# A change to a kernel

A Trainium2 kernel in Tile. Each change is traced through the code before it is run; then its result is given, and at the end why.

## The inputs

From the reference program:

~~~python
D_MODEL = 1024
BATCH = 1
SEQ = 512
DEPTH = 2
N_MIXERS = 2
N_GDN_LAYERS = (DEPTH + N_MIXERS - 1) // N_MIXERS
N_MLA_LAYERS = DEPTH // N_MIXERS
GDN_HEADS = 8
GDN_HEAD_DIM = 128
GDN_KEY_DIM = GDN_HEADS * GDN_HEAD_DIM
GDN_VALUE_DIM = GDN_HEADS * GDN_HEAD_DIM
GDN_CONV = 4
GDN_CHUNK = 64
GDN_IN = 2 * GDN_KEY_DIM + 2 * GDN_VALUE_DIM + 2 * GDN_HEADS
MLA_HEADS = 8
MLA_NOPE = 128
MLA_ROPE = 64
MLA_V = 128
MLA_Q_RANK = 384
MLA_KV_RANK = 256
MLA_IN = MLA_Q_RANK + MLA_KV_RANK + MLA_ROPE
ROPE_THETA = 10000.0
Q_BLOCK = 128
D_FF = ((8 * D_MODEL + 3 * 256 - 1) // (3 * 256)) * 256
N_MOD = 6
EPS = 1e-6
DEPTH_2 = 1
RET_HEADS = 4
RET_QK_DIM = 128
RET_V_DIM = 256
RET_CHUNK = 128
ATTN_Q_HEADS = 16
ATTN_KV_HEADS = 2
ATTN_HEAD_DIM = 64
WINDOW = 128
ATTN_BLOCK = 128
D_FF_2 = -(-8 * D_MODEL // (3 * 256)) * 256
RET_QK = RET_HEADS * RET_QK_DIM
RET_V = RET_HEADS * RET_V_DIM
ATTN_Q = ATTN_Q_HEADS * ATTN_HEAD_DIM
ATTN_KV = ATTN_KV_HEADS * ATTN_HEAD_DIM
def setup_inputs(seed=0):
    out = dict(first_inputs(seed))
    for name, value in second_inputs(seed + 1).items():
        if name != "x":
            out[name + "_2"] = value
    return out
def setup_inputs(seed=0):
    import zlib
    import numpy as np
    out = dict(_drawn_inputs(seed))
    spreads = {}
    factors = {'gdn_norm_g': 3.941,
     'mla_q_norm_g': 8.0,
     'mla_kv_norm_g': 7.739,
     'ln1_g_2': 3.765,
     'b_in_2': 2.796,
     'ret_norm_g_2': 8.0,
     'attn_sinks_2': 64.0,
     'ln2_g_2': 12.15,
     'lnf_g_2': 7.718}
    for name, (base, spread) in spreads.items():
        noise = np.random.default_rng([zlib.crc32(name.encode()), seed]).standard_normal(out[name].shape)
        drawn = base * np.exp(spread * noise) if base else spread * noise
        out[name] = __import__('jax').numpy.asarray(drawn.astype(out[name].dtype))
    for name, factor in factors.items():
        out[name] = (out[name] * factor).astype(out[name].dtype)
    return out
~~~

## The kernel

This version passes the check below. Parts that the changes do not touch are left out, as marked.

~~~python
import itertools
import math
from contextlib import ExitStack, nullcontext
import numpy as np
import concourse.bacc as bacc
import concourse.bass as bass
import concourse.tile as tile
from concourse import mybir
from concourse.bass_utils import run_bass_kernel_spmd
F32 = mybir.dt.float32
F32R = mybir.dt.float32r
I32 = mybir.dt.int32
# ... lines 13 to 16 left out
P = 128
T = 512
D = 1024
# ... lines 20 to 26 left out
def shape_constants():
# ... lines 28 to 33 left out
    for s in (32,):
        same = (i[:, None] // (2 * s)) == (i[None, :] // (2 * s))
        low = ((i[:, None] // s) % 2 == 1) & ((i[None, :] // s) % 2 == 0)
        sq.append((same & low) * 1.0)
# ... lines 38 to 93 left out
    def __init__(self, ap, lo=0, hi=None):
        self.ap, self.lo, self.hi = ap, lo, ap.shape[2] if hi is None else hi
# ... lines 96 to 106 left out
def mm3(nc, ps, whi, wlo, hhi, hlo, first, last):
    nc.tensor.matmul(ps, whi, hhi, start=first, stop=False)
    nc.tensor.matmul(ps, whi, hlo, start=False, stop=False)
    nc.tensor.matmul(ps, wlo, hhi, start=False, stop=last)
class Loom:
    def __init__(self):
        self.t = 0.0
    def run(self, chains, filler, side=None, every=4):
        at = {g: self.t for g in chains}
        count, tries = 0, 0
        while at:
            ready = [g for g in at if at[g] <= self.t]
            for g in ready:
# ... lines 120 to 127 left out
            if ready:
# ... lines 129 to 147 left out
class Norm:
    late = False
    def __init__(self, net, gain, shift=None, pre=None, fresh=None):
        self.net, self.gain, self.shift, self.pre = net, gain, shift, pre
        self.scales = [1.0] if pre is None else [1.0, pre]
        self.acc = [net.nm.tile([P, T], F32, name=f"acc{i}", bufs=1) for i in range(len(self.scales))]
        self.last = [None] * len(self.scales)
        self.h = ([], [])
    def add(self, n, half=None):
# ... lines 157 to 159 left out
        for i, s in enumerate(self.scales):
            sc = s if isinstance(s, float) else s[:, n:n + 1]
            if n == 0:
                nc.scalar.activation(self.acc[i][:, cols], x, AF.Square, scale=sc)
                continue
            sq = net.nm.tile([P, T], F32, name="sq", bufs=3)[:, cols]
            nc.scalar.activation(sq, x, AF.Square, scale=sc)
# ... lines 167 to 172 left out
        ps = net.s("ssps")
# ... lines 174 to 180 left out
    def steps(self, half):
# ... lines 182 to 184 left out
        ps = self.sums(half)
# ... lines 186 to 188 left out
        for k in range(KD):
# ... lines 190 to 195 left out
            t = net.nm.tile([P, T // 2], F32, name="nt", bufs=4)
            nc.vector.scalar_tensor_tensor(t, x, self.gain[:, k:k + 1], rb[0], op0=ALU.mult, op1=ALU.mult)
            if k % 2:
                nc.scalar.activation(t, t, AF.Identity, bias=self.shift[:, k:k + 1])
                net.split(hi, lo, t, pool=True)
# ... lines 201 to 216 left out
        out = []
        for r in rs:
            dg = net.nm.tile([P, 2, P], F32, name="dg")
            for c in range(2):
                nc.vector.tensor_scalar(dg[:, c, :], net.ident, r[:, c:c + 1], None, op0=ALU.mult)
            ps = net.s("bcps")
            nc.tensor.matmul(ps[:, 0:256], net.ones, dg.rearrange("p c t -> p (c t)"), start=True, stop=True)
            out.append((r, ps[:, 0:256]))
        return out
class LateNorm(Norm):
    late = True
    def __init__(self, net, gain, pre=None):
        super().__init__(net, gain, None, pre)
        self.row = net.nm.tile([P, T], F32, name="nrow", bufs=1)
        self.col = net.cst.tile([P, NC4], F32, name="ncol" if pre is None else "ncol2")
    def add(self, n, half=None):
        super().add(n, half)
        net, nc = self.net, self.net.nc
        cols = slice(0, T) if half is None else HALF[half]
        if len(self.h[0]) == n:
            hi, lo = net.hpair(n)
            self.h[0].append(hi)
            self.h[1].append(lo)
        x, g, hi, lo = net.xT[n][:, cols], self.gain[:, n:n + 1], self.h[0][n][:, cols], self.h[1][n][:, cols]
        nc.scalar.activation(hi, x, AF.Copy, scale=g)
        nc.vector.scalar_tensor_tensor(lo, x, g, hi.bitcast(F32), op0=ALU.mult, op1=ALU.subtract)
    def steps(self, half):
        net, nc = self.net, self.net.nc
        cols, ns = HALF[half], len(self.scales)
        ps = self.sums(half)
        yield 0.86 * ns, 6 if ns == 1 else 12
        out = self.rows(ps)
        nc.vector.tensor_copy(self.col[:, 2 * half:2 * half + 2], out[0][0])
        nc.scalar.copy(self.row[:, cols], out[0][1])
        yield 0.43 * ns, 0
        if self.pre is not None:
            for k in range(KD):
                x = net.xT[k][:, cols]
                nc.vector.scalar_tensor_tensor(x, x, self.pre[:, k:k + 1], out[1][1], op0=ALU.mult, op1=ALU.mult)
class Net:
    def __init__(self, tc, I, es):
        self.tc, self.nc, self.I, self.es = tc, tc.nc, I, es
        self.cst = self.pool("cst", 1, es)
        self.sm = self.pool("sm", 4, es)
        self.adp = self.pool("adp", 1, es)
        self.hp = self.pool("hp", 8, es)
        self.xp = self.pool("xp", KD, es)
        self.pp = self.pool("pp", 3, es, space=PSUM)
        self.sp = self.pool("sp", 5, es, space=PSUM)
        self.wide, self.turn, self.lopool, self.quick, self.behind = False, 0, False, False, None
        es.enter_context(tc.manual_schedule(engines={mybir.EngineType.PE}))
    def pool(self, name, bufs, es, **k):
        if k.get("space") is None:
            k["reuse_waits"] = "tile"
# ... lines 271 to 277 stand in the diff
                r = next(gen, END)
            if r is END:
                return
            yield r
    def x(self, name="x"):
        return self.xp.tile([P, T], F32, name=name, tag="x")
    def ps(self, name="ps"):
        if self.wide:
            return self.s(name)
        return self.bank(name)
    def bank(self, name):
        return self.pp.tile([P, T], F32, name=name, tag="pp")
    def s(self, name="sps"):
        self.turn += 1
        if self.wide and self.turn % 8 < 3:
            return self.bank(name)
        return self.sp.tile([P, T], F32, name=name, tag="sp")
    def constants(self):
        nc, I, cst = self.nc, self.I, self.cst
        self.ones = cst.tile([P, P + 232], F32, name="ones")[:, 0:P]
        nc.vector.memset(self.ones, 1.0)
        self.sq = cst.tile([P, 3, P], F32, name="c_sq")
        self.ident, self.triu, self.mneg_up = (self.sq[:, i, :] for i in range(3))
        col = cst.tile([P, 2], F32, name="c_col")
        nc.scalar.dma_start(col, I["c_col"])
        self.invf, self.ropesign = col[:, 0:1], col[:, 1:2]
    def W(self, name, layer=0):
        return Weight(self.I[name][layer])
    def start(self, pool, small, ab, specs):
        nc, I, sm = self.nc, self.I, self.sm
        xs, xt = [], []
        for k in range(0, KD, 2):
            xt.append(pool.tile([P, 2, T], F32, name="xt", bufs=4))
            nc.sync.dma_start(xt[-1], I["xT"][:, k:k + 2, :])
            xs.extend(xt[-1][:, i, :] for i in range(2))
        vec = self.cst.tile([P, NCOL], F32, name="columns")
        self.crow = self.cst.tile([P, D], F32, name="crow")
        nc.sync.dma_start(self.sq[:, 0, :], I["c_sq"][:, 0, :])
        nc.sync.dma_start(self.crow, I["c"].broadcast_to([P, D]))
        nc.sync.dma_start(vec, I["columns"])
        self.v, at = {}, 0
        for key, _, n in COLUMNS:
            self.v[key] = vec[:, at:at + n]
            at += n
        self.adab, self.bin = self.v["adab"], self.v["bin"]
        with self.tc.high_priority(offset=1000):
            acc = pool.tile([P, 2, T], F32, name="xacc")
            for k in range(NC4):
                sq = acc if k == 0 else pool.tile([P, 2, T], F32, name="xsq", bufs=3)
                if k < NC4 - 1:
                    nc.scalar.activation(sq, xt[k], AF.Square)
                else:
                    nc.vector.tensor_tensor(sq[:, 0, :], xt[k][:, 0, :], xt[k][:, 0, :], op=ALU.mult)
                    nc.scalar.activation(sq[:, 1, :], xt[k][:, 1, :], AF.Square)
# ... lines 332 to 345 left out
            for c in range(NC4):
                if c % 2:
                    lasta = nc.scalar.activation(dg[:, c, :], self.ident, AF.Copy, scale=rs[:, c:c + 1])
# ... lines 349 to 353 left out
            nc.scalar.copy(row, ps)
# ... lines 355 to 365 left out
        raw = self.cst.tile([P, 2, KD], F32, name="modraw")
        g = self.cst.tile([P, KD], F32, name="gm00")
        h, ws = ([], []), []
        nf = len(specs)
        order = ["w", 0, "w", 1, 2, "w", 3, "w", 4, 5, 6, 7]
        def load(k):
            ws.append([pool.tile([P, D], F32, name="adaw", bufs=8) for _ in range(2)])
            for v, t in enumerate(ws[-1]):
                nc.sync.dma_start(t, I["ada_w"][0, 8 * v + k])
        def reduce(k):
            for v, t in enumerate(ws[k]):
                nc.vector.tensor_tensor_reduce(t, t, self.crow, 1.0, 0.0, ALU.mult, ALU.add, raw[:, v, k:k + 1])
        def columns(k):
            nc.vector.tensor_tensor(self.mod[:, 0, 0:2, k], raw[:, :, k], self.adab[:, 0:16].rearrange("p (v k) -> p v k", v=2)[:, :, k], op=ALU.add)
# ... lines 380 to 382 left out
        def upper(k):
# ... lines 384 to 386 left out
            nc.scalar.activation(hi, xs[k], AF.Identity, scale=g[:, k:k + 1], bias=self.mod[:, 0, 0, k:k + 1])
            nc.scalar.activation(xs[k], xs[k], AF.Identity, scale=g[:, k:k + 1], bias=self.mod[:, 0, 0, k:k + 1])
        def lower(k):
            (nc.gpsimd if k in [1, 3, 5] else nc.vector).tensor_tensor(h[1][k], xs[k], h[0][k].bitcast(F32), op=ALU.subtract)
        with self.tc.manual_schedule(engines={mybir.EngineType.DVE, mybir.EngineType.Pool, mybir.EngineType.Activation}):
            big, self.wp = self.wp, small
            ah, al = self.panel(ab)
            self.wp = big
# ... lines 395 to 400 left out
                    mm3(nc, pss[i], wh[k], wl[k], h[0][k], h[1][k], k == 0, k == KD - 1)
                upto[i] = max(to, upto[i])
            for e in order:
                if e == "w":
                    self.lopool = len(wts) - 1 in [0, 1, 2]
                    wts.append(self.cols(*specs[len(wts) - 1]))
                    upto.append(0)
                    if len(h[0]) > 1:
                        products(len(wts) - 2, len(h[0]) - 1)
                    continue
                load(e)
                reduce(e)
                if e == 0:
                    normed(0)
                if e:
                    lower(e - 1)
                columns(e)
                if e + 1 < KD:
                    normed(e + 1)
                upper(e)
                for i in range(len(wts)):
                    products(i, e)
            lower(KD - 1)
            for i in range(len(wts)):
                products(i, KD)
        self.lopool = False
        nc.scalar.dma_start(self.sq[:, 1:3, :], I["c_sq"][:, 1:3, :])
        nc.vector.tensor_scalar(self.convh, self.convh, 0.5, None, op0=ALU.mult)
        return h, pss[0], pss[1:]
    def rsqrt(self, x, n, out=None, name="rs"):
        nc, sm = self.nc, self.sm
        y = out if out is not None else sm.tile([P, n], F32, name=name + "y")
        t = sm.tile([P, n], F32, name=name + "t", tag="rst")
        nc.vector.tensor_scalar(y.bitcast(I32), x.bitcast(I32), -0.5, float(0x5F3759DF), op0=ALU.mult, op1=ALU.add)
        for _ in range(3):
            nc.vector.scalar_tensor_tensor(t, y, -0.5, y, op0=ALU.mult, op1=ALU.mult)
            nc.vector.tensor_tensor(t, t, x, op=ALU.mult)
            nc.vector.scalar_tensor_tensor(y, t, 1.5, y, op0=ALU.add, op1=ALU.mult)
        return y
    def ada(self, layer, vecs):
        nc = self.nc
        while self.behind is None:
            yield
        for v in vecs:
            raw = self.sm.tile([P, KD], F32, name="adaraw", bufs=2)
            for k in range(KD):
                wt = self.adp.tile([P, D], F32, name="adaw", bufs=2)
                nc.sync.dma_start(wt, self.I["ada_w"][layer, 8 * v + k])
                yield
                with self.tc.issue_after(self.behind):
                    nc.vector.tensor_tensor_reduce(wt, wt, self.crow, 1.0, 0.0, ALU.mult, ALU.add, raw[:, k:k + 1])
            o = (layer * 6 + v) * KD
            nc.vector.tensor_tensor(self.mod[:, layer, v, :], raw, self.adab[:, o:o + KD], op=ALU.add)
# ... lines 454 to 459 stand in the diff
        assert kc * n <= 1024
        raw = self.wr.tile([P, kc, n], F32, name="wraw", tag="wraw", align_bytes=self.align)
        at = 0
        for w in ws:
            nc.sync.dma_start(raw[:, :, at:at + w.shape[2]], w)
            at += w.shape[2]
# ... lines 466 to 477 stand in the diff
        a, out = 0, ([], [])
        for m in range(-(-w.kn // step)):
            b = a + -(-(w.kn - a) // (-(-w.kn // step) - m))
            hi, lo = self.panel(w.tiles(a, b, c, n))
            out[0].extend(hi[:, i, :] for i in range(b - a))
            out[1].extend(lo[:, i, :] for i in range(b - a))
            a = b
        return out
    def proj(self, ps, wt, h, cols=slice(0, T), ks=None):
        n = len(wt[0])
        for k in range(n) if ks is None else ks:
            mm3(self.nc, ps[:, cols], wt[0][k], wt[1][k], h[0][k][:, cols], h[1][k][:, cols], k == 0, k == n - 1)
            yield
    def stream(self, specs):
        nxt = specs[0][0]()
        for i, (_, h, done, *when) in enumerate(specs):
            while when and not when[0]():
                yield None
            wt, ps = nxt, self.ps()
            n = len(wt[0])
            for k, _ in enumerate(h(ps, wt) if callable(h) else self.proj(ps, wt, h)):
                if k == min(1, n - 1) and i + 1 < len(specs):
                    nxt = specs[i + 1][0]()
                if k < n - 1:
                    yield Q3
            done(ps)
            yield Q3
    def w(self, a, c=0, n=P):
        return lambda: self.cols(a, c, n)
    def hpair(self, k):
        hi = self.hp.tile([P, T], F32R, name=f"hhi{k}", tag="hhi")
        lo = self.hp.tile([P, T], F32R, name=f"hlo{k}", tag="hlo")
        return hi, lo
    def gain(self, layer, i):
        g = self.cst.tile([P, KD], F32, name=f"gm{layer}{i}")
        self.nc.vector.scalar_tensor_tensor(g, self.mod[:, layer, 3 * i + 1, :], 1.0,
                                            self.v[("mix", "ffn")[i]][:, KD * layer:KD * (layer + 1)], op0=ALU.add, op1=ALU.mult)
        return g
    def add_to_x(self, n, ps, gate, cols=slice(0, T)):
        x = self.xT[n][:, cols]
        if gate is None:
            self.nc.vector.tensor_tensor(x, ps[:, cols], x, op=ALU.add)
        else:
            self.nc.vector.scalar_tensor_tensor(x, ps[:, cols], gate if isinstance(gate, float) else gate[:, n:n + 1], x, op0=ALU.mult, op1=ALU.add)
    def residual(self, w, h, gate, norm, firsts=(), side=lambda: None, pre=None, nh=4):
        pre, wt, fw = pre or {}, {}, []
        loom, done, ready = Loom(), {}, {}
        kn = w.kn
        last = list(range(KD - nh, KD))
        out = []
        def get(n):
            self.lopool, self.off = n >= 8, 16 if n >= KD - nh else 0
            if n < KD and n not in wt:
# ... lines 531 to 533 left out
            self.lopool, self.off = False, 0
        def products():
# ... lines 536 to 549 left out
            for half, cols in enumerate(HALF):
# ... lines 551 to 558 left out
                done[half] = loom.t + (3 if half else 1.2)
                if norm.late:
                    ready[half] = loom.t + 1.8
# ... lines 562 to 564 left out
            for half, cols in enumerate(HALF):
                while ready.get(half, 1e9) > loom.t:
# ... lines 567 to 571 left out
        def statistics(half):
            while done.get(half, 1e9) > loom.t:
                yield 0, 0.3
            yield from norm.steps(half)
            ready.setdefault(half, loom.t + 1.5)
        f = products()
        loom.run([self.first(statistics(0)), self.first(statistics(1))], f)
        loom.t += 10
# ... lines 580 to 584 left out
        ps = self.s(name)
        return [ps[:, 0:256], ps[:, 256:512]]
    def tr4(self, src):
        ps = self.s("trps")
# ... lines 589 to 591 left out
    def gdn_gates(self, pool, ps):
        nc, I = self.nc, self.I
        abT = self.g_gh("abT")[0:16, :]
        nc.vector.tensor_copy(abT, ps[0:16, :])
        ps = self.s("abps2")
# ... lines 597 to 618 left out
        nc.scalar.activation(beta, ab[:, :, 8:16], AF.Exp, scale=-1.0)
# ... lines 620 to 623 left out
        ps = self.s("gcps")
# ... lines 625 to 637 left out
    def gdn_conv(self, t1, ps, ch):
        nc = self.nc
        y, z = t1("cy"), t1("cz")
        if self.quick:
            ps, raw = t1("craw"), ps
            nc.scalar.copy(ps, raw)
        w = lambda i: self.convh[:, i, ch:ch + 1]
        nc.scalar.activation(y, ps, AF.Copy, scale=w(3))
        if ch >= 16:
            for i in (2, 1, 0):
                nc.vector.scalar_tensor_tensor(y[:, 3 - i:T], ps[:, 0:T - 3 + i], w(i), y[:, 3 - i:T], op0=ALU.mult, op1=ALU.add)
        else:
            nc.scalar.activation(z[:, 1:T], ps[:, 0:T - 1], AF.Copy, scale=w(2))
            nc.gpsimd.memset(z[:, 0:1], 0.0)
            nc.vector.scalar_tensor_tensor(y[:, 2:T], ps[:, 0:T - 2], w(1), y[:, 2:T], op0=ALU.mult, op1=ALU.add)
            nc.vector.scalar_tensor_tensor(z[:, 3:T], ps[:, 0:T - 3], w(0), z[:, 3:T], op0=ALU.mult, op1=ALU.add)
            nc.gpsimd.tensor_tensor(y, y, z, op=ALU.add)
        nc.scalar.activation(z, y, AF.Tanh)
        nc.vector.scalar_tensor_tensor(y, z, 1.0, y, op0=ALU.add, op1=ALU.mult)
        return y
    def gdn_keys(self, h, hl, q, k, lp, st):
# ... lines 659 to 673 left out
        junk = self.g_hd.tile([P, 2, T], mybir.dt.bfloat16, name="junk", tag="junk", bufs=1)
# ... lines 675 to 677 left out
        nc.scalar.copy(st.kraw, kps)
# ... lines 679 to 684 left out
        st.b = b = self.g_hd.tile([P, 4, NC4], F32, name="gb", bufs=8)
# ... lines 686 to 691 left out
        st.nt, st.at = self.g_gh("nt"), dm
# ... lines 693 to 704 left out
    def gdn_invert(self, n, lp, out):
# ... lines 706 to 709 left out
        xp = self.g_pr.tile([n, 1024], F32, name="xp")
# ... lines 711 to 713 left out
        for j in range(31):
# ... lines 715 to 717 left out
            for r, e in cut:
                a = e - r
                t = self.g_pr.tile([n, 160], F32, name="xt_", tag="xt_", bufs=2)[:, 0:a * m].rearrange("p (i m) -> p i m", i=a)
# ... lines 721 to 738 left out
    def gdn_head(self, h, st, v, sg, sc, scans, done):
        nc, sm = self.nc, self.sm
        t2 = self.g_t2
# ... lines 742 to 744 left out
        def scaled(out, ps, col):
            for c, cs in enumerate(CS):
                nc.scalar.activation(out[:, cs], ps[:, cs], AF.Copy, scale=col[:, c:c + 1])
# ... lines 748 to 768 left out
        up, low = slice(0, 64), slice(64, P)
        y2 = t2("iy")
        yps = self.s("yps")
        for cs in CS:
            nc.tensor.matmul(yps[low, cs][:, up], nt[up, cs][:, low], x[up, cs][:, up], start=True, stop=True)
        nc.vector.tensor_copy(v4(y2)[low, :, up], v4(yps)[low, :, up])
        yield 0.5, 1.2
        p2 = self.s("p2")
        for cs in CS:
            nc.tensor.matmul(p2[up, cs][:, up], y2[low, cs][:, up], xt[low, cs][:, low], start=True, stop=True)
        nc.vector.tensor_tensor(v4(xt)[up, :, low], v4(p2)[up, :, up], v4(xt)[up, :, low], op=ALU.add)
# ... lines 780 to 783 left out
        for cs in CS[1:]:
            nc.tensor.matmul(wps[:, cs], kg[:, cs], xt[:, cs], start=True, stop=True)
        u, wt = vt, kg
        scaled(u, ups, b[:, 0, :])
        nc.scalar.copy(wt[:, P:T], wps[:, P:T])
        yield 1.5, 1
        while self.scans >= scans():
            yield 0, Q3
        self.scans += 1
        ops = self.s("o_ps")
        S = None
        for c, cs in enumerate(CS):
            vn = u[:, cs]
            if c:
                nc.tensor.matmul(sc[:, 0:P], wt[:, cs], S, start=True, stop=True)
                vn = self.g_hd.tile([P, P], F32, name="vn", bufs=LANES)
                nc.vector.scalar_tensor_tensor(vn, sc, b[:, 1, c:c + 1], u[:, cs], op0=ALU.mult, op1=ALU.add)
                nc.tensor.matmul(ops[:, cs], st.qd[:, cs], S, start=True, stop=False)
                yield 0.43, 0.9
            if c < 3:
                nc.tensor.matmul(sc, kd[:, cs], vn, start=True, stop=True)
                S2 = self.g_hd.tile([P, P], F32, name="S", bufs=LANES + 1)
                if c:
                    nc.vector.scalar_tensor_tensor(S2, S, gl[:, c:c + 1], sc, op0=ALU.mult, op1=ALU.add)
                else:
                    nc.vector.tensor_copy(S2, sc)
                S = S2
            nc.tensor.matmul(ops[:, cs], st.at[:, cs], vn, start=c == 0, stop=True)
            yield 0.43, 0.6
        m = sm.tile([P, NC4], F32, name="gos")
        junk = self.g_hd.tile([P, 2, T], mybir.dt.bfloat16, name="junk2", tag="junk", bufs=1)
        for c, cs in enumerate(CS):
            nc.scalar.activation(junk[:, 0, cs], ops[:, cs], AF.Square, accum_out=m[:, c:c + 1])
        nc.vector.scalar_tensor_tensor(m, m, 1.0 / 128, b[:, 3, :], op0=ALU.mult, op1=ALU.add)
        rs = self.rsqrt(m, NC4, name="gor")
        ot = u
        scaled(ot, ops, rs)
        yield 0, 10
        otp = self.tr4(ot)
        o = self.g_gh("of")
        nc.vector.scalar_tensor_tensor(o, otp, self.g_gh_, sg, op0=ALU.mult, op1=ALU.mult)
        self.scans -= 1
        yield 0.43, 0
        done(o)
    def gdn(self):
        nc, I = self.nc, self.I
        w = self.W("gdn_w_in")
        R = dict(side="right")
        tile_ = lambda pool, tag: lambda name: pool.tile([P, T], F32, name=name, tag=tag)
        with ExitStack() as es, ExitStack() as e2, ExitStack() as e3:
            self.weights(es, 2, **R)
            wg = self.wr, self.wp
            with self.tc.tile_pool(name="start", bufs=1, **R) as sp:
                with self.tc.tile_pool(name="startw", bufs=4, **R) as self.wp, self.tc.tile_pool(name="startab", bufs=1, **R) as small:
# ... lines 838 to 844 stand in the diff
            self.g_gh = tile_(gh, "gh")
            self.lev = g1.tile([P, 2 * P + 24], F32, name="lev")[:, 0:P]
            nc.scalar.dma_start(self.lev, I["c_sq"][:, 4, :])
            self.g_gh_ = g1.tile([P, 1], F32, name="gh_")
            nc.vector.tensor_scalar(self.g_gh_, self.v["gdn"], 0.5, None, op0=ALU.mult)
            got, ready, sts, of, lps, inv = {}, {}, {}, {}, {}, {0: [], 1: []}
            loom = Loom()
            gates = self.gdn_gates(g1, abps)
            keyed, cut = [0], (0, H1)
# ... lines 854 to 869 stand in the diff
                when = lambda: keyed[0] >= i - 2
                return [(self.w(w, P * i), h, conv(("q", i), self.g_t1, i), when),
                        (self.w(w, 1024 + P * i), h, conv(("k", i), self.g_t1, 8 + i), when)]
            def vg(i):
                when = lambda: len(of) >= i - 6
                return [(self.w(w, 2048 + P * i), h, conv(("v", i), self.g_t2, 16 + i), when),
                        (self.w(w, 3072 + P * i), h, gate(i), when)]
            next(gates)
            with self.tc.issue_after(self.g_last.ins):
                for i, ps in enumerate(pss):
                    (qk(0) + qk(1))[i][2](ps)
            order = [(qk, i) for i in range(2, H1)] + [(vg, i) for i in range(H1)]
            F = self.stream([t for make, i in order for t in make(i)])
            side = self.ada(0, (2, 3, 4))
            until = lambda *keys: all(ready.get(k, 1e9) <= loom.t for k in keys)
            def keys():
                yield 0, 7
                yield from self.first(gates, 300)
                for i in range(H1):
                    while not until(("q", i), ("k", i)):
                        yield 0, Q3
                    g = group(i)
                    if i in cut:
                        lps[g] = gdr.tile([16 * (cut[g + 1] - i), 32, 32], F32, name=f"lp{g}")
                    sts[i] = Ctx()
                    yield from self.gdn_keys(i, i - cut[g], got.pop(("q", i)), got.pop(("k", i)), lps[g], sts[i])
                    keyed[0] = i + 1
                    if i >= 2:
                        sts[i].away = gdr.tile([P, 2, T], F32, name="away", bufs=6)
                        for j, t in enumerate((sts[i].kraw, sts[i].qd)):
                            nc.sync.dma_start(sts[i].away[:, j, :], t)
            def invert():
                for g in range(len(cut) - 1):
                    while keyed[0] < cut[g + 1]:
                        yield 0, Q3
                    yield 0, 2
                    self.quick = True
                    yield 0, 4
                    yield from self.gdn_invert(16 * (cut[g + 1] - cut[g]), lps[g], inv[g])
                    self.quick = False
                    ready["inv", g] = loom.t + 10
            def heads(first):
                def fetch(i):
                    self.gdn_fetch(i - cut[group(i)], sts[i], inv[group(i)])
                    if i >= 2:
                        sts[i].kraw, sts[i].qd = self.g_gh("kraw"), self.g_gh("qd")
                        for j, t in enumerate((sts[i].kraw, sts[i].qd)):
                            nc.sync.dma_start(t, sts[i].away[:, j, :])
                    ready["x", i] = loom.t + 6
                while todo:
                    i = todo.pop(0)
                    while not until(("g", i), ("v", i), ("inv", group(i))):
                        yield 0, Q3
                    if ("x", i) not in ready:
# ... lines 924 to 928 left out
                    for n, r in enumerate(self.gdn_head(i, sts[i], got.pop(("v", i)), got.pop(("g", i)), scb[0][:, CS[first]], scans, lambda o: split(i, o))):
                        yield r
                        if n == 11 and todo and ("x", todo[0]) not in ready:
# ... lines 932 to 941 left out
            def split(i, o):
                hi, lo = (gh.tile([P, T], F32R, name=x, tag="gh") for x in ("ohi", "olo"))
                self.split(hi, lo, o)
                oh[i], of[i], ready["o", i] = (hi, lo), True, loom.t + 2
# ... lines 946 to 951 left out
            def spare(n):
                wt = ([], [])
                for j in range(2):
                    raw = self.g_t2("oraw").rearrange("p (k n) -> p k n", k=4)
                    nc.sync.dma_start(raw, wo.tiles(4 * j, 4 * j + 4, n * P, P)[0])
                    hi, lo = (self.g_t2(x).bitcast(F32R).rearrange("p (k n) -> p k n", k=4) for x in ("owh", "owl"))
                    self.split(hi, lo, raw)
# ... lines 959 to 961 left out
            def tail():
# ... lines 963 to 967 left out
                for k in range(KD):
                    while not until(("o", k)):
# ... lines 970 to 977 left out
                        elif self.xT[0] is None and all(("x", i) in ready for i in range(H1)):
# ... lines 979 to 988 left out
            loom.run([self.first(heads(i), 100) for i in range(LANES)] + [self.first(keys(), 600), self.first(invert(), 100)], fill, side, 2)
            loom.t += 100
# ... lines 991 to 994 left out
            self.nm = self.pool("nm", 2, self.es)
            self.weights(self.es, 4)
# ... lines 997 to 1004 left out
    def ffn_firsts(self, l):
        wg, wu, _ = self.ffn_weights(l)
        return [self.w(wg), self.w(wu), self.w(wg, P), self.w(wu, P)]
    def pair_weights(self, w1, w2, c, pool, out):
# ... lines 1009 to 1011 left out
        g, u = (self.wr.tile([P, KD, P], F32, name="wraw", tag="wraw") for _ in range(2))
# ... lines 1013 to 1015 left out
        for s, w, t in ((b, w2, b), (a, w1, a)):
            nc.gpsimd.dma_start(u[:, s], half(w, t), accum_op=ALU.add)
        def unit(raw):
            hl = [self.wp.tile([P, 1088], F32R, name=x, tag=x)[:, 16:1040].rearrange("p (k n) -> p k n", k=KD) for x in ("whi", "wlo")]
            self.split(*hl, raw)
# ... lines 1021 to 1023 left out
        add = lambda o, x, y: nc.vector.tensor_tensor(o, x, y, op=ALU.add)
# ... lines 1025 to 1027 left out
        raw = pool.tile([P, KD // 2, P], F32, name="uraw")
        nc.sync.dma_start(raw, half(w2, b))
# ... lines 1030 to 1032 left out
        self.split(*hl, raw)
        out.append(hl)
        yield
    def token_sums(self, before, pool, out):
        nc = self.nc
        lo, hi = HALF
        for j in range(KD // 2):
            x = []
            for k in (j, j + KD // 2):
                x.append(self.nm.tile([P, T], F32, name="sq", bufs=3))
                if before.late:
                    nc.scalar.activation(x[-1], self.xT[k], AF.Copy, scale=before.gain[:, k:k + 1])
# ... lines 1045 to 1052 left out
            for i, y in enumerate(x):
                self.split(*(a.rearrange("p i t -> p (i t)")[:, T * i:T * (i + 1)] for a in (th, tl)), y)
            out.append((th, tl))
            yield
    def ffn(self, l, before, first, gate, norm, firsts, side=None):
        nc, h = self.nc, before.h
        wg, wu, wd = self.ffn_weights(l)
        with ExitStack() as es:
            fa, ft, fs, fu = self.pool("ffa", 8, es), self.pool("fft", 4, es), self.pool("ffs", 2, es), self.pool("ffu", 1, es)
            sg, fo, sums = {}, {}, []
# ... lines 1063 to 1069 left out
            def upper(ar, a):
                ah, al = fa.tile([P, T], F32R, name="ah"), fa.tile([P, T], F32R, name="al")
                self.split(ah, al, ar)
                a[0].append(ah)
                a[1].append(al)
            def gate_done(c):
                def done(ps):
                    fo[c] = fs.tile([P, 2, T], F32, name="fo")
                    sg[c] = fo[c][:, 0, :]
                    if before.late:
                        nc.vector.tensor_tensor(sg[c], ps, before.row, op=ALU.mult)
                        gated(sg[c])
                    else:
                        nc.scalar.activation(sg[c], ps, AF.Silu)
                return done
            def up_done(c, a):
                def done(ps):
                    ar = fo.pop(c)[:, 1, :]
                    self.behind = nc.vector.tensor_tensor(ar, ps, sg.pop(c), op=ALU.mult).ins
# ... lines 1089 to 1106 left out
            def two(c, a):
# ... lines 1108 to 1112 left out
                def run():
# ... lines 1114 to 1120 left out
                    sg, ar = fo[:, 0, :], fo[:, 1, :]
# ... lines 1122 to 1124 left out
                    p1 = self.nm.tile([P, T // 2], F32, name="nt", bufs=4)
                    nc.scalar.copy(p1, p15[:, lo])
# ... lines 1127 to 1133 left out
                    x = self.nm.tile([P, T // 2], F32, name="nt", bufs=4)
# ... lines 1135 to 1137 left out
                    if before.late:
                        nc.vector.tensor_tensor(sg, sg, before.row, op=ALU.mult)
                    gated(sg)
                    products(p4, lo, u[3], 0, S(2))
                    tt(ar[:, lo], p4[:, lo], ar[:, lo])
                    self.behind = nc.vector.scalar_tensor_tensor(ar, ar, -1.0, sg, op0=ALU.mult, op1=ALU.mult).ins
                    upper(ar, a)
                    yield False
                return lambda: self.pair_weights(wg, wu, c * P, fu, u), run
            todo, (make, paired) = [], self.paired(l)
            for g, (lo, hi) in enumerate(FGROUPS):
                a = ([], [])
                for c in range(lo, hi):
# ... lines 1151 to 1155 left out
                    else:
                        todo += [one(wg, c, h, gate_done(c)), one(wu, c, h, up_done(c, a))]
# ... lines 1158 to 1171 left out
            if side is not None:
                drain(side)
                self.rope_tables(lambda name: self.nm.tile([P, T], F32, name=name, tag="sq", bufs=3))
# ... lines 1175 to 1178 left out
    def rope_tables(self, t):
        nc, I = self.nc, self.I
        tab = self.adp.tile([P, 2, T], F32, name="tab", tag="adaw", bufs=2)
# ... lines 1182 to 1220 left out
    def latent_norm(self, xs, gain, width, out):
        nc, sm = self.nc, self.sm
        n = len(xs)
        sq = [self.nm.tile([P, T], F32, name="sq", bufs=3) for _ in xs]
# ... lines 1225 to 1227 left out
        ps = self.s("lnps")
# ... lines 1229 to 1236 left out
        dg = self.nm.tile([P, NC4, P], F32, name="ldg", bufs=1)
# ... lines 1238 to 1243 left out
        for k, x in enumerate(xs):
            nc.vector.scalar_tensor_tensor(x, x, gain[:, k:k + 1], rb, op0=ALU.mult, op1=ALU.mult)
            self.split(out[0][k], out[1][k], x)
    def mla(self, h, first, gate, norm, firsts):
        nc, I, sm = self.nc, self.I, self.sm
        scale = 192.0 ** -0.5
        with ExitStack() as es:
            mp = self.pool("mla", 37, es)
            t = lambda name: mp.tile([P, T], F32, name=name, tag="m")
            tr = lambda name: mp.tile([P, T], F32R, name=name, tag="m")
            mask = self.pool("mmask", 1, es).tile([P, T], F32, name="mask")
            dgs = self.pool("mdg", 4, es)
            nc.gpsimd.memset(mask[:, 0:384], 0.0)
            nc.scalar.dma_start(mask[:, 384:512], I["c_sq"][:, 3, :])
            loom, ready = Loom(), {}
            until = lambda *keys: all(ready.get(k, 1e9) <= loom.t for k in keys)
            cq, ckv, hkv, hq = [], [t("ckv"), t("ckv")], ([tr("kvh"), tr("kvh")], [tr("kvl"), tr("kvl")]), ([], [])
            for c, ps in zip(ckv, first):
                nc.scalar.copy(c, ps)
            kr = t("kr")
            nc.scalar.copy(kr, first[2])
            self.rotate(t, kr, 32, self.cos, self.sin)
            def latent(ps):
                cq.append(t("cq"))
                nc.scalar.copy(cq[-1], ps)
                if len(cq) == 3:
                    ready["cq"] = loom.t + 1
            def norms():
                yield from self.latent_norm(ckv, self.v["mkv"], 256, hkv)
                ready["hkv"] = loom.t + 2
# ... lines 1274 to 1280 left out
                ready["hq"] = loom.t + 1
# ... lines 1282 to 1284 left out
            def keys_values(p):
# ... lines 1286 to 1288 left out
                for j in range(2):
# ... lines 1290 to 1294 left out
                    nc.scalar.copy(kn[2 * p + j], ps)
# ... lines 1296 to 1306 left out
            def queries(p):
                wn = self.panel(self.W("mla_w_uqn").tiles(0, 3, 256 * p, 256))
                wr = self.panel(self.W("mla_w_uqr").tiles(0, 3, P * p, P))
                while not until("hq"):
                    yield None
                for j in (2, 0, 1):
                    ps = self.ps()
                    hl = wr if j == 2 else [a[:, :, P * j:P * (j + 1)] for a in wn]
# ... lines 1315 to 1318 left out
                    nc.scalar.copy(q, ps)
# ... lines 1320 to 1324 left out
                ready["q", p] = loom.t + (1 if p else 7)
# ... lines 1326 to 1338 left out
            def attend():
                while units:
# ... lines 1341 to 1351 left out
                    for j in two:
                        ps, m, e = pss[j], sm.tile([P, 4], F32, name="mm", bufs=8), t("me")
                        nc.vector.tensor_tensor_reduce(e[:, 0:nk], ps[:, 0:nk], mask[:, T - nk:T], 1.0, NEG, ALU.add, ALU.max, m[:, 0:1])
                        nc.vector.tensor_scalar(m[:, 1:2], m[:, 0:1], -scale, None, op0=ALU.mult)
                        nc.scalar.activation(e[:, 0:nk], e[:, 0:nk], AF.Exp, bias=m[:, 1:2], scale=scale, accum_out=m[:, 2:3])
# ... lines 1357 to 1361 left out
                    for j, tp in zip(two, self.two(qi, "mtp")):
# ... lines 1363 to 1365 left out
                        ((nc.scalar.copy, nc.vector.tensor_copy)[j])(pts[j][:, 0:nk], tp[:, 0:nk])
                    yield 0.214 * (qi + 1), 1.2
                    for j in two:
# ... lines 1369 to 1375 left out
                        if left[hh] == 0:
                            oh[hh] = tr("oh"), tr("ol")
                            self.split(*oh[hh], opsum[hh])
# ... lines 1379 to 1381 left out
            loom.run([self.first(norms(), 300)] + [self.first(attend(), 300) for _ in range(2)], f)
            loom.t += 100
# ... lines 1384 to 1391 left out
    def ret_head(self, hh, t, c, q, k, v, sg, bank, done):
# ... lines 1393 to 1395 left out
        nc.scalar.activation(kd, kt, AF.Copy, scale=c.kdec[:, hh:hh + 1])
# ... lines 1397 to 1432 left out
        for i in range(NC4):
            half = slice(256 * (i % 2), 256 * (i % 2) + 256)
            o, y = ops[i // 2][:, half], yn[i // 2][:, half]
            if i % 2:
                nc.scalar.activation(y, o, AF.Identity, scale=rs[:, i:i + 1], bias=var[:, 1, i:i + 1])
# ... lines 1438 to 1440 left out
        for j in range(2):
# ... lines 1442 to 1446 left out
            nc.vector.scalar_tensor_tensor(sg[j], tp, c.rgh[:, f:f + 1], sg[j], op0=ALU.mult, op1=ALU.mult)
            done(sg[j])
            yield 0.43, 0
    def swa_tile(self, i, t, c, q, bank, done):
# ... lines 1451 to 1454 left out
        for u in range(2):
# ... lines 1456 to 1461 left out
            st = sm.tile([P, 4, 2, 2], F32, name="sst", bufs=6)
            m, nm, su, es = (st[:, a, :, :] for a in range(4))
# ... lines 1464 to 1469 left out
            for e in range(2):
                for x, a, z in at:
                    nc.scalar.activation(ex[e][:, a:z], ex[e][:, a:z], AF.Exp, bias=nm[:, e, x:x + 1], scale=0.125, accum_out=su[:, e, x:x + 1])
            nc.vector.tensor_tensor(es, sink, nm, op=ALU.add)
            nc.scalar.activation(es, es, AF.Exp)
            nc.vector.tensor_tensor(su, su, es, op=ALU.add)
            rs = su
            nc.vector.reciprocal(rs, su)
            for e in range(2):
                for x, a, z in at:
                    if e:
                        nc.vector.tensor_scalar(ex[e][:, a:z], ex[e][:, a:z], rs[:, e, x:x + 1], None, op0=ALU.mult)
                    else:
                        nc.scalar.activation(ex[e][:, a:z], ex[e][:, a:z], AF.Copy, scale=rs[:, e, x:x + 1])
            yield 0.0017 * sum(2 * (z - a) for _, a, z in at) / 2, 10
            pt = []
            for e in range(2):
# ... lines 1487 to 1492 left out
                (nc.vector.tensor_copy if e else nc.scalar.copy)(pt[e][:, a:T], tp[:, a:T])
            yield 0.107 * (8 if u else 6), 1.5
            for x, a, z in at:
                b = 2 * u + x
                for y in range(a, z, P):
                    kc = b + 1 - (z - y) // P
                    for e in range(2):
                        nc.tensor.matmul(o[rows[e], CS[b]], c.vt[:, kc * P + 64 * g:kc * P + 64 * g + 64], pt[e][:, y:y + P],
# ... lines 1501 to 1503 left out
    def block2(self, before, first, norm, firsts):
        nc, I, sm, h = self.nc, self.I, self.sm, before.h
        w = self.W("w_in_2")
        with ExitStack() as es:
            mp = self.pool("b2", 35, es)
            t = lambda name: mp.tile([P, T], F32, name=name, tag="m")
            tr = lambda name: mp.tile([P, T], F32R, name=name, tag="m")
            b1 = self.pool("b2c", 1, es)
            c = Ctx()
            c.S = self.pool("b2s", 4, es)
            away = self.pool("b2d", 1, es, space=bass.MemoryType.DRAM).tile([P, KD, T], F32, name="away")
# ... lines 1515 to 1519 left out
            for i in range(2):
                x = self.adp.tile([P, 2, T], F32, name="tab", tag="adaw", bufs=2)
# ... lines 1522 to 1538 left out
            loom, got, ready = Loom(), {}, {}
            until = lambda *keys: all(ready.get(k, 1e9) <= loom.t for k in keys)
            oa, ob, raw = ([], []), ([None] * KD, [None] * KD), {}
# ... lines 1542 to 1547 left out
            def rot(key, b, half):
                def done(ps):
                    o = 0 if half == 64 else 2
                    got[key], ready[key] = self.rotate(t, biased("rx", ps, b), half, tab[o], tab[o + 1]), loom.t + 15
                return done
            def silu(hh, j):
                def done(ps):
# ... lines 1555 to 1557 left out
                    nc.scalar.activation(s, y, AF.Tanh, scale=0.5)
                    nc.vector.scalar_tensor_tensor(s, s, 1.0, y, op0=ALU.add, op1=ALU.mult)
                    got["g", hh, j], ready["g", hh, j] = s, loom.t + 2
                return done
            def values(hh):
                wt = []
                def weights():
                    if not wt:
                        self.off = 48
                        wt.append(self.cols(w, 1024 + 256 * hh, 256))
                        self.off = 0
# ... lines 1569 to 1578 left out
                def done(g):
                    def run(ps):
# ... lines 1581 to 1585 left out
                        got["v", hh, g], ready["v", hh, g] = x, loom.t + 1.5
                    return run
                return [(weights, products(g), done(g)) for g in range(2)]
            def gate(key, b):
                def done(ps):
                    th[key] = t("gth")
                    nc.vector.tensor_tensor(th[key], ps, before.row, op=ALU.mult)
                    nc.scalar.activation(th[key], th[key], AF.Tanh, bias=binh[:, b:b + 1], scale=0.5)
                return (self.w(w, b * P), h, done)
            def branch_a(n):
                def done(ps):
                    mg[n] = self.x("mg")
                    nc.vector.scalar_tensor_tensor(mg[n], th.pop(("a", n)), 1.0, ps, op0=ALU.add, op1=ALU.mult)
                    if n == KD - 1:
                        del oa[0][:], oa[1][:]
                        for i in list(raw):
                            halves(i, raw.pop(i))
                return (self.w(self.W("w_ret_out_2"), n * P), oa, done, lambda: len(oa[0]) == KD)
            mh = ([], [])
            def branch_b(n):
                def done(ps):
# ... lines 1607 to 1610 left out
                    self.split(hi, lo, x)
# ... lines 1612 to 1616 left out
            def halves(i, x):
                ob[0][i], ob[1][i] = tr("obh"), tr("obl")
                self.split(ob[0][i], ob[1][i], x)
            def swa_out(i):
                def done(ps):
                    if oa[0]:
                        raw[i] = t("sof")
                        nc.scalar.copy(raw[i], ps)
# ... lines 1625 to 1627 left out
            def ret_out(x):
                a, b = tr("oah"), tr("oal")
                self.split(a, b, x)
# ... lines 1631 to 1638 left out
            def vals(ps):
                x = biased("sv", ps, 33)
                ready["sv"] = loom.t + 1
                got["sv"] = x
# ... lines 1643 to 1666 left out
            def chain(bank):
                while heads:
# ... lines 1669 to 1671 left out
                    yield from self.ret_head(hh, t, c, got.pop(("q", hh)), got.pop(("k", hh)), [got.pop(("v", hh, g)) for g in range(2)],
                                             [got.pop(("g", hh, j)) for j in range(2)], bank, ret_out)
                while tiles:
# ... lines 1675 to 1677 left out
                    if "sv" in got:
                        vps = self.tr4(got.pop("sv"))
# ... lines 1680 to 1682 left out
                    yield from self.swa_tile(i, t, c, got.pop(("sq", i)), bank, swa_out(i))
            self.wide = False
            loom.run([self.first(chain(bank), 200) for bank in (self.bank, self.s)], f)
            loom.t += 100
# ... lines 1687 to 1694 left out
class Finish(Norm):
    def __init__(self, net, out):
        super().__init__(net, net.v["lnf"])
        self.out = out
        self.dg = net.adp.tile([P, KD, P], F32, name="lnfd", tag="adaw", bufs=2)
        for k in range(KD):
            net.nc.gpsimd.tensor_scalar(self.dg[:, k, :], net.ident, self.gain[:, k:k + 1], None, op0=ALU.mult)
    def steps(self, half):
        net, nc = self.net, self.net.nc
        tile_ = lambda: net.hp.tile([P, 2, T // 2], F32, name="fo", tag="hhi")
        if half == 0:
# ... lines 1706 to 1708 left out
            row = net.nm.tile([P, T // 2], F32, name="nt", bufs=4)
            nc.scalar.copy(row, ps)
            yield 0.43, 0
            out = self.out[0].rearrange("(p a) (b t) -> p (a b) t", p=P, t=T // 2)
            for k in range(KD):
                if k % 2 == 0:
                    o = tile_()
                nc.scalar.activation(o[:, k % 2, :], net.xT[k][:, HALF[0]], AF.Copy, scale=self.gain[:, k:k + 1])
# ... lines 1717 to 1733 left out
        for c in range(2):
            for g in range(2):
# ... lines 1736 to 1738 left out
                else:
                    nc.scalar.activation(o, pss[g, c], AF.Copy, scale=rs[:, c:c + 1])
                (nc.sync if g else nc.scalar).dma_start(self.out[1, CS[c], T * g:T * (g + 1)], o)
        yield 2.6, 0
def build(tc, I, out):
    with ExitStack() as es:
        n = Net(tc, I, es)
# ... lines 1746 to 1755 left out
    arrays, I = {}, {}
    for name, a in {**laid_out(inputs), **shape_constants()}.items():
        arrays[f"in_{name}_dram"] = a
        I[name] = nc.dram_tensor(f"in_{name}_dram", a.shape, mybir.dt.from_np(a.dtype), kind="ExternalInput").ap()
# ... lines 1760 to 1764 left out
~~~

## The check

Each version is built for the chip and then run in the instruction-level simulator with its race detector on. The run must end, and the outputs must be finite and agree with the reference within bounds. A version can fail by a data race, a semaphore race, a deadlock, NaN or inf, wrong values, a read of memory that it has not written, or a refusal by the build. The simulator fills memory that was never written with NaN and refuses most reads of bytes that still belong to an earlier tile. Tile gives a tile its slot at its first write; tiles of one tag take their slots in the order in which the code first writes them, while other ready work may be reordered; a deadlock over slots is found when the kernel is built.

## Change 1, to the kernel above

~~~diff
--- before.py
+++ after.py
@@ -271,7 +271,7 @@
         return es.enter_context(self.tc.tile_pool(name=name, bufs=bufs, **k))
     def weights(self, es, n, **k):
         self.wr, self.wp = self.pool("wr", 2 if k else 5, es, **k), self.pool("wp", n, es, **k)
-        self.align, self.off = 512 if k else None, 0
+        self.align, self.off, self.low = 512 if k else None, 0, dict(bufs=3) if k else {}
     def first(self, gen, offset=300):
         while True:
             with self.tc.high_priority(offset=offset):
@@ -454,6 +454,8 @@
     def split(self, dst_hi, dst_lo, raw, pool=False):
         self.nc.scalar.copy(dst_hi, raw)
         (self.nc.gpsimd if pool else self.nc.vector).tensor_tensor(dst_lo, raw, dst_hi.bitcast(F32), op=ALU.subtract)
+    def ahead(self):
+        return self.tc.high_priority(offset=1000) if self.quick else nullcontext()
     def panel(self, ws):
         nc = self.nc
         kc, n = ws[0].shape[1], sum(w.shape[2] for w in ws)
@@ -466,12 +468,17 @@
         if self.align is None:
             hi, lo = (self.wp.tile([P, 1088], F32R, name=x, tag=x)[:, self.off:self.off + kc * n].rearrange("p (k n) -> p k n", k=kc) for x in ("whi", "wlo"))
         else:
-            hi, lo = (self.wp.tile([P, kc, n], F32R, name=x, tag=x) for x in ("whi", "wlo"))
+            hi, lo = (self.wp.tile([P, kc, n], F32R, name=x, tag=x, **k) for x, k in (("whi", {}), ("wlo", self.low)))
         parts = 2 if kc > 1 else 1
         cut = [kc * i // parts for i in range(parts + 1)]
         for a, b in zip(cut, cut[1:]):
-            with self.tc.high_priority(offset=1000) if self.quick else nullcontext():
-                self.split(hi[:, a:b, :], lo[:, a:b, :], raw[:, a:b, :], pool=self.lopool)
+            with self.ahead():
+                if self.quick:
+                    nc.scalar.copy(hi[:, a:b, :], raw[:, a:b, :])
+                    nc.scalar.activation(lo[:, a:b, :], raw[:, a:b, :], AF.Copy, scale=-1.0)
+                    nc.gpsimd.dma_start(lo[:, a:b, :], ws[0][:, a:b, :], accum_op=ALU.add)
+                else:
+                    self.split(hi[:, a:b, :], lo[:, a:b, :], raw[:, a:b, :], pool=self.lopool)
         return hi, lo
     def cols(self, w, c=0, n=P):
         step = 1024 // n
@@ -838,7 +845,7 @@
                     h, abps, pss = self.start(sp, small, self.W("gdn_w_ab").tiles(0, KD, 0, 16),
                                               [(w, c) for c in (0, 1024, P, 1024 + P, 2 * P, 1024 + 2 * P)[:4]])
             self.wr, self.wp = wg
-            gh, g1 = self.pool("gh", 25, es, **R), self.pool("gd1", 1, es, **R)
+            gh, g1 = self.pool("gh", 24, es, **R), self.pool("gd1", 1, es, **R)
             self.g_t1 = self.g_t2 = tile_(self.pool("gt", 23, e2, **R), "gt")
             self.g_hd, self.g_pr = self.pool("ghd", 2, e2, **R), self.pool("gpr", 1, e3, **R)
             self.g_dr = gdr = self.pool("gdr", 2, es, space=bass.MemoryType.DRAM)
@@ -854,16 +861,18 @@
             group = lambda i: int(i >= cut[1])
             def conv(key, t, ch):
                 def done(ps):
-                    got[key], ready[key] = self.gdn_conv(t, ps, ch), loom.t + 8
+                    with self.ahead():
+                        got[key], ready[key] = self.gdn_conv(t, ps, ch), loom.t + 8
                 return done
             def gate(i):
                 def done(ps):
                     sg = self.g_t2("sg")
-                    if self.quick:
-                        ps, raw = self.g_t2("graw"), ps
-                        nc.scalar.copy(ps, raw)
-                    nc.scalar.activation(sg, ps, AF.Tanh, scale=0.5)
-                    nc.vector.scalar_tensor_tensor(sg, sg, 1.0, ps, op0=ALU.add, op1=ALU.mult)
+                    with self.ahead():
+                        if self.quick:
+                            ps, raw = self.g_t2("graw"), ps
+                            nc.scalar.copy(ps, raw)
+                        nc.scalar.activation(sg, ps, AF.Tanh, scale=0.5)
+                        nc.vector.scalar_tensor_tensor(sg, sg, 1.0, ps, op0=ALU.add, op1=ALU.mult)
                     got["g", i], ready["g", i] = sg, loom.t + 3
                 return done
             def qk(i):
~~~

### Trace

1. The diff, hunk by hunk.
 - `weights` gains `self.low`: `dict(bufs=3)` when called with `**k` (the `side="right"` call), else `{}`.
 - `ahead()` is new: high priority with offset 1000 when `self.quick`, otherwise a null context.
 - `panel`, branch with `self.align` set: tag "whi" keeps the pool's bufs and tag "wlo" takes `**self.low`. Shape is [P, kc, n] F32R in whichever pool `self.wp` names at that moment.
 - `panel`, loop over two cuts of kc: when quick, hi is a ScalarE copy, lo is a ScalarE copy with scale -1.0, and a GpSimd DMA accumulates `ws[0][:, a:b, :]` into lo.
 - `gdn`: pool "gh" goes from 25 to 24 bufs.
 - `conv` and `gate`: their ScalarE, VectorE and GpSimd work goes inside `self.ahead()`.

2. Quick-branch arithmetic. Is `lo` still raw minus hi? hi is raw rounded to F32R. `nc.scalar.activation(lo[...], raw[...], AF.Copy, scale=-1.0)` also writes an F32R tile, so lo holds the negated rounding, -hi. The DMA then adds the unrounded weight, giving w - hi. The scheme depends on rounding being symmetric in sign and on the sum keeping the residual. `raw` was loaded from the same `ws`, so the values agree. The arithmetic is sound as written.

3. Is the accumulating DMA legal and ordered? The Trainium skill's DMA page ties accumulate and cast to GpSimd-issued DMAs, and this one is `nc.gpsimd.dma_start`. The page also says a float32r destination always casts, so this DMA both casts and accumulates. The existing accumulate in `pair_weights` has an F32 destination, so it does not settle the combination; the Trainium skill does not say that it is refused. Ordering: the DMA reads and writes `lo`, written just before by ScalarE, and the matmuls read `lo` afterwards. These are ordinary tile accesses, so Tile places the waits. The two cuts, k 0..3 and 4..7, are disjoint, so no accumulate meets another on the same bytes.

4. Does `ws[0]` cover all the columns? `raw` is filled by walking every `w` of `ws`, with `at += w.shape[2]`, so the quick branch needs a one-element list. The quick specs are 128-column blocks at P * i plus multiples of 1024. `Weight.tiles` is left out, so the list length cannot be read there. No fault is shown.

5. Which pools receive `bufs=3`? `self.weights(es, 2, **R)` runs first in `gdn`, so from then on `self.align` is 512 and `self.low` is `dict(bufs=3)`. In the main "wp" pool that means whi 2 and wlo 3, a growth of one slot. But before that pool serves the stream, `gdn` opens `tile_pool(name="startw", bufs=4, **R) as self.wp` and `tile_pool(name="startab", bufs=1, **R) as small`, then calls `self.start(...)`. Inside `start`, panels go through the same `panel` with `self.align` still 512. So "wlo" in startw now has 3 slots where it had 4, and "whi" there stays at 4. "wlo" in startab rises from 1 to 3, at 8 * 16 * 4 = 512 bytes each, which is harmless.

6. Does `start` need four lo panels in startw at once? The specs are `[...][:4]`, four blocks. `self.panel(ab)` runs with `self.wp = small`, so it takes nothing from startw. Then `self.wp = big` restores startw. `order = ["w", 0, "w", 1, 2, "w", 3, "w", 4, 5, 6, 7]` has four "w" entries, each doing `wts.append(self.cols(*specs[len(wts) - 1]))`; the index shows that `wts` begins with the ab panel. In `cols`, n = 128 makes step 1024 // 128 = 8, and K = 1024 gives kn = 8, so each call makes one panel: one whi and one wlo of [P, 8, 128]. That is 4 whi and 4 wlo in startw.

7. Lifetimes, by hand.
 - First "w": wlo slot 0. Then e = 0.
 - Second "w": slot 1. Then e = 1, 2.
 - Third "w": slot 2. Then e = 3.
 - Fourth "w": a fourth wlo is needed, and only three slots exist. It must wait for one of them to come free, and slot 0 is held by the first spec's panel.
 When is that panel last read? `mm3(nc, pss[i], wh[k], wl[k], h[0][k], h[1][k], k == 0, k == KD - 1)` reads `wl[k]` for k up to 7, and k = 4..7 can be issued only once h for 4..7 exists. Those come from e = 4..7, after the fourth "w". `for i in range(len(wts)): products(i, KD)` at the end brings every i to KD. So slot 0 is freed only after products with k = 7, later in the code.

8. Could the scheduler reorder to get out? The loop runs inside `self.tc.manual_schedule(engines={DVE, Pool, Activation})`, and PE is in a manual schedule from `Net.__init__`. For the fourth panel `self.lopool = len(wts) - 1 in [0, 1, 2]` gives index 3, so False, and its lo split is a VectorE `tensor_tensor`. That instruction waits for slot 0. The later VectorE instructions stand behind it: `reduce(4)` to `reduce(7)`, `columns(4)` onward, and `lower(4)`, `lower(6)` and `lower(7)`. `upper(4)` needs `self.mod[:, 0, 0, 4:5]`, which comes from `columns(4)` on VectorE. Hence h[0][4] is never made, PE never reaches k = 4 of the first panel, and slot 0 is never released. The cycle is: fourth lo write → last read of first lo → h for 4..7 → VectorE instructions after the fourth lo write.

9. Does the per-tile `bufs` really override the pool? `net.nm.tile(..., bufs=3)` on pool "nm", created with 2, and `name="adaw", bufs=8` on "start", created with 1, use the argument that way. `start` has eight pairs of adaw through it. Could `self.quick` change this path? `quick` is False in `start`, so the old split runs and only the slot count differs.

10. The rest, briefly. "gh" at 24: which gh tiles are live together depends on left-out lines, so whether 24 suffice is open. Space in the gdn phase: wlo adds 4096 bytes per partition and gh gives back 2048, a net of about 2 KiB; the total cannot be formed. `ahead()` around `conv` and `gate` changes priorities only. The nested `if self.quick` in `gate` keeps `ps` bound before use.

11. Weighing. The certain fault is three "wlo" slots for four panels that all live to the end of `start`, with the engines in program order. No schedule avoids it, and the build looks for slot deadlocks. A refusal of the casting accumulate or a lack of space is possible but not shown. The expectation is that the build reports a deadlock over the "wlo" slots of startw.

Verdict before the run: it deadlocks (chance of passing: 4 in 100).

### Result

The version deadlocked.

~~~text
DeadlockException: Deadlock detected!
Tile ix_2874 (needed by I-2876, InstMemset from kernel.py::742) is waiting for a slot of tag 'x' of pool 'xp' (bufs=8); all of that tag's slots are held by ix_2371, ix_2383, ix_2395, ix_2744, ixt_2372, ixt_2384, ixt_2396, ixt_2745.
Tile wlo_324 (needed by I-326, InstTensorTensor from kernel.py::456) is waiting for a slot of tag 'wlo' (without tag= or offset=, a tile's tag is its name) of pool 'startw' (bufs=3); all of that tag's slots are held by wlo_208, wlo_230, wlo_284.
Tile adaw_2709 (needed by I-2710, InstDMACopy from kernel.py::448) is waiting for a slot of tag 'adaw' (without tag= or offset=, a tile's tag is its name) of pool 'adp' (bufs=2); all of that tag's slots are held by adaw_2577, adaw_2652.
Tile wraw_822 (needed by I-823, InstDMACopy from kernel.py::466) is waiting for a slot of tag 'wraw' (without tag= or offset=, a tile's tag is its name) of pool 'wr' (bufs=2); all of that tag's slots are held by wraw_321, wraw_632.
Tile whi_634 (needed by I-636, InstTensorCopy from kernel.py::455) is waiting for a slot of tag 'whi' (without tag= or offset=, a tile's tag is its name) of pool 'wp' (bufs=2); all of that tag's slots are held by whi_576, whi_591.
If the tiles on a line above must be live at the same time, raise bufs= for their tag or give some of them another tag.
  line 1770, in kernel: with tile.TileContext(nc) as tc:
~~~

## Trying a fix

Steps 5 to 8 found it: wlo_324, written by the VectorE split at line 456, waits in startw (bufs=3) behind wlo_208, wlo_230 and wlo_284. The `dict(bufs=3)` set in `weights` reaches startw too. It must apply only once `start` has returned and the main wp pool is restored.

~~~diff
--- before.py
+++ after.py
@@ -272,5 +272,5 @@
     def weights(self, es, n, **k):
         self.wr, self.wp = self.pool("wr", 2 if k else 5, es, **k), self.pool("wp", n, es, **k)
-        self.align, self.off, self.low = 512 if k else None, 0, dict(bufs=3) if k else {}
+        self.align, self.off, self.low = 512 if k else None, 0, {}
     def first(self, gen, offset=300):
         while True:
@@ -846,4 +846,5 @@
                                               [(w, c) for c in (0, 1024, P, 1024 + P, 2 * P, 1024 + 2 * P)[:4]])
             self.wr, self.wp = wg
+            self.low = dict(bufs=3)
             gh, g1 = self.pool("gh", 24, es, **R), self.pool("gd1", 1, es, **R)
             self.g_t1 = self.g_t2 = tile_(self.pool("gt", 23, e2, **R), "gt")
~~~

During `start` both tags of startw again have four slots for four panels, and startab has one for its single panel. The stream still gets three wlo slots in wp. The wp pool stands open during `start`, so that phase holds 4096 bytes per partition more than in the passing kernel; the printed tiles leave room. The open risks are 24 slots in gh, space in the gdn phase, and the accumulating DMA into an F32R tile. Chance of passing: 66 in 100.

The patched version passed the check.

The run confirms the cause: with `self.low` empty during `start`, the deadlock is gone, and the version passes in the simulator, though the patched version was not run on a chip. The patch cures the fault. It keeps three "wlo" slots for the stream, and gives up only the smaller count in startw and the larger one in startab. That "the printed tiles leave room" was a guess at left-out lines. Setting `self.low` to `{}` around the call of `start` would serve too.

## Why change 1 failed

A tile's own `bufs` replaces the count of the pool it is taken from, as the message's count for a pool opened with `bufs=4` confirms. A setting kept on `self` therefore follows every pool that `self.wp` comes to name. Before the change both tags in `panel` took the pool's own count, so each of the four panels that stay in use through `start` had a slot.

On a chip. The build stops while the instructions are being ordered, so no program exists and nothing reaches a chip.

The trace in hindsight. The verdict was right. Step 5 decided it, by following `self.low` into `startw`; steps 7 and 8 closed the cycle. The message shows that the waiting lo split is an InstTensorTensor, as step 8 has it; that it runs on VectorE follows from the code, since `self.lopool` is False at index 3.

Step 4 rested on the left-out `Weight.tiles`, step 10 on left-out "gh" uses and an incomplete space total, and step 6 inferred from the index that `wts` begins with the ab panel. The patched version keeps the quick branch with its casting accumulate, 24 "gh" slots and three "wlo" slots in the main pool, so the check accepts all of these together.

To carry over. When a change gives a tag its own `bufs` in a helper that allocates from a pool held in a reassignable attribute, list every pool the helper serves while the setting is live, and count how many of that tag's tiles must live at once in each.
